# A change to a kernel

A Trainium2 kernel in raw Bass. Each change is traced through the code before it is run; then its result is given, and at the end why.

## The inputs

From the reference program:

~~~python
D_MODEL = 1024
BATCH = 1
SEQ = 512
DEPTH = 2
DEC_BATCH = 8
DEC_SEQ = 8
PAST_LEN = 4096
PAGE_SIZE = 128
N_MIXERS = 2
N_LAYERS_A = (DEPTH + 1) // 2
N_LAYERS_B = DEPTH // 2
PLE_DIM = 256
CONV_W = 4
D_RNN = 1536
N_BLOCKS_A = 6
BLOCK_A = D_RNN // N_BLOCKS_A
LRU_C = 8.0
INNER_M = 2 * D_MODEL
N_HEADS_M = 4
HEAD_DIM_M = INNER_M // N_HEADS_M
QKV_BLOCK = 4
N_QKV_BLOCKS = INNER_M // QKV_BLOCK
CHUNK_M = 64
D_FF = ((8 * D_MODEL + 3 * 256 - 1) // (3 * 256)) * 256
EPS = 1e-6
kernel_name = "hybrid_rglru_mlstm_decoder_step"
~~~

The reference program's inputs, by name, type and shape:

~~~text
x_prompt: float32 [1, 512, 1024]
x_sample: float32 [8, 8, 1024]
state_rglru_conv: float32 [1, 8, 3, 1536]
state_rglru_h: float32 [1, 8, 1536]
state_mlstm_conv: float32 [1, 8, 3, 2048]
state_mlstm_C: float32 [1, 8, 4, 512, 512]
state_mlstm_n: float32 [1, 8, 4, 512]
state_mlstm_m: float32 [1, 8, 4]
p_prompt: float32 [2, 1, 512, 256]
p_sample: float32 [2, 8, 8, 256]
norm_mix: float32 [2, 1024]
norm_ffn: float32 [2, 1024]
norm_final: float32 [1024]
rg_w_in: float32 [1, 1024, 3072]
rg_conv_w: float32 [1, 4, 1536]
rg_conv_b: float32 [1, 1536]
rg_w_r: float32 [1, 6, 256, 256]
rg_b_r: float32 [1, 1536]
rg_w_i: float32 [1, 6, 256, 256]
rg_b_i: float32 [1, 1536]
rg_lambda: float32 [1, 1536]
rg_w_out: float32 [1, 1536, 1024]
ml_w_in: float32 [1, 1024, 4096]
ml_conv_w: float32 [1, 4, 2048]
ml_conv_b: float32 [1, 2048]
ml_w_q: float32 [1, 512, 4, 4]
ml_w_k: float32 [1, 512, 4, 4]
ml_w_v: float32 [1, 512, 4, 4]
ml_w_gates: float32 [1, 6144, 8]
ml_b_gates: float32 [1, 8]
ml_norm: float32 [1, 2048]
ml_w_out: float32 [1, 2048, 1024]
ffn_w_up: float32 [2, 1024, 5632]
ffn_w_down: float32 [2, 2816, 1024]
ple_w_proj: float32 [2, 256, 1024]
ple_w_gate: float32 [2, 1024, 1024]
ple_b_gate: float32 [2, 1024]
~~~

## The kernel

This version passes the check below. Parts that the changes do not touch are left out, as marked.

~~~python
import itertools
from contextlib import ExitStack, contextmanager
import concourse.bass as bass
from concourse import mybir
F32 = mybir.dt.float32
F32R = mybir.dt.float32r
ALU = mybir.AluOpType
ACT = mybir.ActivationFunctionType
ds = bass.ds
P = 128
D_MODEL, SEQ, DEC_B, DEC_S = 1024, 512, 8, 8
N_STOK = DEC_B * DEC_S
GROUP_T = N_STOK // 2
T = SEQ + N_STOK
HALF_T = T // 2
HALF_TP = SEQ - HALF_T
D_RNN, INNER, D_FF, PLE = 1536, 2048, 2816, 256
CONV_W, TAIL = 4, 3
HEADS, HD = 4, 512
CX, CR, CI, CF = D_MODEL // P, D_RNN // P, INNER // P, D_FF // P
# ... lines 21 to 95 left out
PIECES = [(h + {"hn": -1, "next qs": 1, "next ks": 1}.get(name, 0), name.split()[-1], banks)
          for h in range(HEADS) for name, banks in head_order(h)] + [(HEADS - 1, "hn", (4,))]
BANKS = {(h, name): banks for h, name, banks in PIECES}
DONE = {(h, name): i + 1 for i, (h, name, _) in enumerate(PIECES)}
DIAG_USED = [max(DONE[h, name] for name in ("v4", "qt", "qs", "kt", "ks", "vs")) for h in range(HEADS)]
def at(h, name):
    return BANKS[h, name][0]
FREED = {(h, name, b): sum(b in banks for _, _, banks in PIECES[:i + 1])
         for i, (h, name, own) in enumerate(PIECES) for b in own}
PROBS_AT = [0, 512, 896, 1152, 1280]
TOKEN_TILES = [(i * P, min(P, T - i * P)) for i in range(-(-T // P))]
# ... lines 107 to 109 left out
        self.step, self.at, self.k, self.j, self.per = step, 0, 0, None, 0
# ... lines 111 to 134 left out
def hybrid_trunk(nc, I, O):
    ctx = ExitStack()
    with ctx:
        def sb_in(stack, name, shape, dt=F32):
            return stack.enter_context(nc.sbuf_tensor(name, shape, dt))
# ... lines 140 to 142 left out
        def sem(name, credit=0):
            s = ctx.enter_context(nc.semaphore(name))
            credits[id(s)] = credit
            return s
# ... lines 147 to 202 left out
        with ExitStack() as p1:
            above(p1, "weights1", 24)
            A_HI, A_LO = sb_in(p1, "A_HI", kb36, F32R), sb_in(p1, "A_LO", kb36, F32R)
# ... lines 206 to 222 left out
        with ExitStack() as pt:
# ... lines 224 to 227 left out
        with ExitStack() as p0:
# ... lines 229 to 243 left out
        with ExitStack() as pl:
            above(pl, "weightsl", 24 + 36)
            X_ROWS = sb_in(pl, "X_ROWS", [P, len(TOKEN_TILES), D_MODEL])
# ... lines 247 to 250 left out
        with ExitStack() as pj:
            above(pj, "weightsj", 24 + 36)
            P_PROJ = sb_in(pj, "P_PROJ", [P, CX, T])
        P_HI, P_LO = G_HI[:, CX - 2:CX, :], G_LO[:, CX - 2:CX, :]
        with ExitStack() as pf:
            above(pf, "weightsf", 24 + 70)
# ... lines 257 to 262 stand in the diff
            with ExitStack() as p2a:
                above(p2a, "inputs2", 36)
                XM_PAD = sb_in(p2a, "XM_PAD", [P, 2, WPAD + 1])
                CONV_OUT = sb_in(p2a, "CONV_OUT", [P, 2, WPAD + 1])
                GATE_W = sb_in(p2a, "GATE_W", [P, 3 * CI, 4, 8])
# ... lines 268 to 290 stand in the diff
        spare = RG_STATE_IN[:, :, :].rearrange("p c r -> p (c r)")
        rows_of = [SAMPLE_ROWS[:, :, :], spare[:, 0:3 * N_STOK].rearrange("p (k t) -> p k t", k=3)]
        KEY_SEL = spare[:, 3 * N_STOK:3 * N_STOK + 8].rearrange("p (g j) -> p g j", g=2)
# ... lines 294 to 299 stand in the diff
        psv = ps[:, :, :].rearrange("p (s m h) n -> p s m h n", s=2, m=2)
        raw_loaded = [sem(f"raw_loaded{i}") for i in range(4)]
        hi_ready = sem("hi_ready")
# ... lines 303 to 307 left out
        x_loaded = [sem(f"x_loaded{i}") for i in range(len(TOKEN_TILES))]
# ... lines 309 to 331 left out
        stored, y_stored, y_tile = sem("stored"), sem("y_stored"), [sem(f"y_tile{i}") for i in range(len(TOKEN_TILES))]
# ... lines 333 to 340 left out
        piece_done = sem("piece_done")
        bank_freed = [sem(f"bank{i}_freed") for i in range(8)]
# ... lines 343 to 345 left out
        v_stack_hi, kw_hi, k_sums = sem("v_stack_hi"), sem("kw_hi"), sem("k_sums")
        den_squared = sem("den_squared")
# ... lines 348 to 353 stand in the diff
        states_out, xf_ready = sem("states_out"), sem("xf_ready")
        G_MIX, G_FFN, C_RCW, C_RCB, C_BR, C_BI, C_LAM = 0, 16, 32, 80, 92, 104, 116
# ... lines 356 to 382 left out
        def _(sp):
# ... lines 384 to 490 left out
            with nc.allow_non_contiguous_dma(reason="small weights and gate vectors, once"):
                for i, name in enumerate(("ml_w_q", "ml_w_k", "ml_w_v")):
                    sp.dma_start(QKV_BLOCKS[:, i, 0:CI], I[name][0].rearrange("(c b) i o -> (b i) c o", c=CI)).then_inc(wqkv_loaded, 16)
                for i in range(4):
                    for m in range(3):
                        sp.dma_start(GATE_W[i:P:4, m * CI:m * CI + CI],
                                     I["ml_w_gates"][0, m * INNER:m * INNER + INNER].rearrange("(c b o) g -> b c (o g)", c=CI, o=4)
# ... lines 498 to 504 left out
            def o_job(m):
                for k in range(4):
                    slab(w_slab(ml_in, k, slice(INNER + m * 256, INNER + m * 256 + 256)))
            def load_c(n):
                slot, (u, half) = n % CSLOTS, divmod(n % (2 * UNITS), 2)
                g, kc = divmod(u, 4)
                b = 4 * g + 2 * half
                sp.wait_ge(c_stored[slot], 16 * (n // CSLOTS) + 16 * FIRST)
                sp.dma_start(C_HALVES[:, slot], I["state_mlstm_C"][0, b:b + 2, n // (2 * UNITS), kc * P:kc * P + P, :]
                             .rearrange("b p v -> p b v")).then_inc(c_loaded[slot], 16)
            def store_c(n):
                h, slot, (u, half) = n // (2 * UNITS), n % CSLOTS, divmod(n % (2 * UNITS), 2)
                g, kc = divmod(u, 4)
                b = 4 * g + 2 * half
                for bank in (4 + 2 * half, 5 + 2 * half):
# ... lines 520 to 531 stand in the diff
                    sp.wait_ge(bank_freed[bank], FREED[h - 1, name, bank])
                sp.wait_ge(piece_done, DONE[h - 1, "ds"])
                sp.dma_start(PROBS[:, 0:SEQ], ROWS_KEPT[h:h + 1, 0:SEQ].broadcast_to([P, SEQ])).then_inc(rows_spread, 16)
# ... lines 535 to 541 left out
            sp.dma_start(ROWS_KEPT[:, 0:T], MAX_ROW[:, :]).then_inc(rows_stored, 16)
            sp.dma_start(ROWS_KEPT[:, T:2 * T], EXP_ROW[:, :]).then_inc(rows_stored, 16)
            sp.dma_start(ROWS_KEPT[:, 2 * T:2 * T + N_STOK], OLD_W_ROW[:, :]).then_inc(rows_stored, 16)
            sp.wait_ge(rows_stored, 48)
            sp.dma_start(EXP_NEG_M[:, 0:SEQ], ROWS_KEPT[0:1, T:T + SEQ].broadcast_to([P, SEQ])).then_inc(rows_spread, 16)
            for h in range(HEADS):
                for v in range(2 * UNITS):
# ... lines 549 to 552 left out
                        o_job(0)
                    store_c(n)
                    if n and n - 1 + CSLOTS < HALVES:
# ... lines 556 to 563 stand in the diff
                if g:
                    for m in range(4, 8):
                        o_job(m)
                with loop(sp, 2, {lo_t: 8}) as j:
                    for m in range(2):
                        for k in range(4):
# ... lines 570 to 576 stand in the diff
                             (O["rg_h_s"].rearrange("l b d -> (l b) d"), RG_ROWS[24:32, :]),
                             (O["rg_conv_p"].rearrange("l b t d -> (l b t) d"), RG_ROWS[32:35, :]),
                             (O["rg_h_p"].rearrange("l b d -> (l b) d"), RG_ROWS[35:36, :]),
                             (O["ml_conv_s"].rearrange("l b t d -> (l b t) d"), ML_ROWS[0:24, :]),
                             (O["ml_conv_p"].rearrange("l b t d -> (l b t) d"), ML_ROWS[24:27, :]),
                             (O["ml_n_s"].rearrange("l b h (k p) -> (l b h k) p", p=P), N_ROWS[:, 0, :]),
                             (O["ml_n_p"].rearrange("l b h (k p) -> (l b h k) p", p=P), N_ROWS[0:16, 1, :])):
# ... lines 584 to 586 left out
            with nc.allow_non_contiguous_dma(reason="m, 36 numbers"):
                sp.dma_start(O["ml_m_p"].rearrange("l b h -> h (l b)"), M_OUT[:, 0:1]).then_inc(stored, 16)
                sp.dma_start(O["ml_m_s"].rearrange("l b h -> h (l b)"), M_OUT[:, 1:1 + DEC_B]).then_inc(stored, 16)
            for i, (t0, n) in enumerate(TOKEN_TILES):
                sp.wait_ge(y_tile[i], 2 if i in (0, 4) else 1)
                dst = O["y_prompt"][0, t0:t0 + n, :] if t0 < SEQ else O["y_sample"].rearrange("b t d -> (b t) d")
                sp.dma_start(dst, Y_ROWS[0:n, i, :]).then_inc(y_stored, 16)
            sp.wait_ge(stored, 16 * 10)
            sp.wait_ge(y_stored, 16 * len(TOKEN_TILES))
# ... lines 596 to 602 stand in the diff
            uses = [Tally(), Tally()]
            scans, ys = Tally(), Tally()
            phase = [0]
            def split_lo():
# ... lines 607 to 615 left out
                pool.tensor_tensor(W_LO[:, s], W_RAW[:, s], W_HI[:, s].bitcast(F32), ALU.subtract).then_inc(lo_ready, 1)
# ... lines 617 to 627 left out
            pool.memset(QKV_BLOCKS[:, :, CI:CI + 4, :], 0.0)
# ... lines 629 to 700 left out
            def g_lo(j, dst_h, dst_l, src):
                pool.tensor_tensor(dst_l[:, ds(j * 2, 2), :], src[:, :, :], dst_h[:, ds(j * 2, 2), :].bitcast(F32),
                                   ALU.subtract).then_inc(y_lo, 1)
# ... lines 704 to 772 left out
            pool.tensor_tensor(GATE_FOLD[:, 0:CI, 0:8], w[:, 0:CI], w[:, CI:2 * CI], ALU.add)
            pool.tensor_copy(GATE_FOLD[:, CI:2 * CI, 0:8], w[:, 2 * CI:3 * CI]).then_inc(et_ready, 1)
# ... lines 775 to 798 left out
            def key_tokens(h):
                bank = at(h, "ks")
                pool.wait_ge(bank_freed[bank], FREED[h, "ks", bank])
                pool.wait_ge(piece_done, DONE[h - 1, "nt"])
                for g in range(2):
                    t0 = SEQ + g * GROUP_T
                    for c in range(4):
                        ins = pool.tensor_copy(
# ... lines 807 to 812 stand in the diff
            v_stack(0)
            for h in range(HEADS):
                pool.wait_ge(exp_done, h + 1)
# ... lines 816 to 819 left out
                    key_tokens(h)
                if h + 1 < HEADS:
# ... lines 822 to 827 stand in the diff
                                   ALU.subtract).then_inc(y_lo, 1)
            misc.adv(STATE_JOBS)
# ... lines 830 to 848 left out
        def _(act):
# ... lines 850 to 858 left out
            def split_hi():
# ... lines 860 to 864 left out
                if isinstance(n, int) and n in SUM_SLABS:
# ... lines 866 to 869 left out
                    act.activation(SUM_HI[:, s], SUM_RAW[:, s], ACT.Copy).then_inc(hi_ready, 1)
# ... lines 871 to 875 left out
                act.activation(W_HI[:, s], W_RAW[:, s], ACT.Copy).then_inc(hi_ready, 1)
# ... lines 877 to 937 left out
            def xc_split(s):
# ... lines 939 to 943 left out
                act.activation(XC_HI[:, :, SEQ:T].rearrange("p m (b t) -> p m b t", b=DEC_B),
                               x[:, :, XB0:XB0 + DEC_B * SEG].rearrange("p m (b t) -> p m b t", b=DEC_B)[:, :, :, 0:DEC_S],
                               ACT.Copy).then_inc(xc_hi, 1)
# ... lines 947 to 980 left out
            def y_split(b):
                act.wait_ge(y_ready, b + 1)
                act.activation(Y_HI[:, 2 * b:2 * b + 2, :], Y_F32[:, :, :], ACT.Copy).then_inc(y_hi, 1)
# ... lines 984 to 1038 left out
            def sums_hi(layer, i):
                act.wait_ge(t_raw, 4 * layer + i + 1)
                act.activation(T_HI[:, 2 * i:2 * i + 2, :], TOKEN_SUMS[i % 2][:, :, :], ACT.Copy).then_inc(t_hi, 1)
            def first_product(layer, g, j):
                q = seven_number(layer, g, j)
                act.wait_ge(product_done, 4 * q + 1)
                act.activation(FIRST_PRODUCT[:, :], ps[:, seven_banks(g, j)[0][0], 0:HALF_T], ACT.Copy).then_inc(first_out, 1)
            def ffn(layer, gain, last_out, gh):
# ... lines 1047 to 1052 left out
                for g, (g0, gn) in enumerate(GROUPS):
                    for j in range(gn // 2):
# ... lines 1055 to 1082 left out
                        act.activation(gh[:, 2 * j:2 * j + 2, :], GATED[:, :, :], ACT.Copy).then_inc(y_hi, 1)
                    ks = gn // 2
                    lastg = g == len(GROUPS) - 1
                    if lastg:
                        act.wait_ge(misc_done, misc.adv() + FIRST)
                        act.activation(P_HI[:, :, 0:SEQ], ps[:, 0:4:2, 0:SEQ], ACT.Copy)
                        act.activation(P_HI[:, :, SEQ:T], ps[:, 1:4:2, 0:N_STOK], ACT.Copy).then_inc(pt_hi, 1)
# ... lines 1090 to 1097 left out
            def project(P_PROJ):
                for m in range(4):
# ... lines 1100 to 1103 left out
                    act.activation(pair4(P_PROJ[:, 2 * m:2 * m + 2, :]), psum4(s), ACT.Copy).then_inc(psum_freed[s], 1)
# ... lines 1105 to 1131 left out
            def last_ple(P_PROJ):
# ... lines 1133 to 1164 left out
                for i, c0 in ((0, 4 * P), (2, 0), (4, 4 * P)):
                    n = TOKEN_TILES[i][1]
                    act.wait_ge(gained, 9 + i)
                    act.activation(Y_ROWS[0:n, i, c0:], Y_ROWS[0:n, i, c0:], ACT.Copy, scale=RSTD_COLS[0:n, i:i + 1]).then_inc(y_tile[i], 1)
            ffn(0, G_FFN, A_HI, G_HI)
            ple(P_PROJ, G_MIX + 8, B_HI, 3)
            def ml_pads(n):
                if n:
                    act.wait_ge(conv_done, RG_N + n + FIRST)
                act.activation(XM_PAD[:, :, XB0:XB0 + DEC_B * SEG].rearrange("p m (b t) -> p m b t", b=DEC_B)[:, :, :, 0:TAIL],
                               ML_CONV_IN[:, 2 * n:2 * n + 2, :].rearrange("p m (b t) -> p m b t", b=DEC_B), ACT.Copy).then_inc(pads_ready, 1)
            def value(h, i):
                n, bank = TOKEN_TILES[i][1], at(h, f"v{i}")
                act.wait_ge(piece_done, DONE[h, f"v{i}"])
                act.activation(V_ROWS[0:n, i, :], ps[0:n, bank, :], ACT.Copy).then_inc(bank_freed[bank], 1)
            ml_pads(0)
            for n in range(8):
# ... lines 1182 to 1193 left out
                act.activation(ms, samples[:, :, :, TAIL:SEG], ACT.Copy).then_inc(xm_copied, 1)
                act.activation(ML_CONV_OUT[:, 2 * n:2 * n + 2, 0:24].rearrange("p m (b t) -> p m b t", b=DEC_B), samples[:, :, :, DEC_S:SEG], ACT.Copy)
                act.activation(ML_CONV_OUT[:, 2 * n:2 * n + 2, 24:27], XM_PAD[:, :, XB0 - TAIL:XB0], ACT.Copy).then_inc(tails_out, 1)
# ... lines 1197 to 1205 left out
                cp, cs = tight(XC[:, 2 * n:2 * n + 2, :])
                act.activation(cp, CONV_OUT[:, :, 0:SEQ], ACT.Silu)
                act.activation(cs, CONV_OUT[:, :, XB0:XB0 + DEC_B * SEG].rearrange("p m (b t) -> p m b t", b=DEC_B)[:, :, :, 0:DEC_S],
                               ACT.Silu).then_inc(xc_silu, 1)
            def query(h, c):
                bank = BANKS[h, "qt"][c]
                act.wait_ge(piece_done, DONE[h, "qt"])
                act.activation(Q_T[:, c, 0:SEQ], ps[:, bank, :], ACT.Copy).then_inc(bank_freed[bank], 1)
            def sample_columns(h, name, t):
                bank = at(h, name)
                act.wait_ge(piece_done, DONE[h, name])
                act.activation(t[:, :, SEQ:T], ps[:, bank, 0:4 * N_STOK].rearrange("p (c t) -> p c t", c=4), ACT.Copy)\
                    .then_inc(bank_freed[bank], 1)
            def value_stack(h):
                b0 = at(h, "vs")
                act.wait_ge(piece_done, DONE[h, "vs"])
                act.wait_ge(v_neg, 1)
                for g in range(2):
                    ins = act.activation(V_STACK[:, g, :], ps[:, b0 + g, :], ACT.Copy, scale=V_NEG[:, g, h:h + 1])
                ins.then_inc(v_stack_hi, 1)
            def key_stack(h):
                act.wait_ge(piece_done, DONE[h, "st"])
                act.wait_ge(lo_rows, 1)
                for g, bank in enumerate(BANKS[h, "st"]):
                    ins = act.activation(KW_STACK[:, g, :], ps[:, bank, :], ACT.Copy, scale=LO_ROWS[:, 0:1])
# ... lines 1231 to 1235 left out
            def weighted_keys(h):
                for i in range(4):
                    bank = at(h, f"r{i}")
# ... lines 1239 to 1244 stand in the diff
                act.activation(XC[:, 4 * h + v, 0:SEQ], ps[:, bank, :], ACT.Copy).then_inc(bank_freed[bank], 1)
            def sample_values(h, g):
                act.wait_ge(piece_done, DONE[h, f"n{g}"])
                act.activation(NUM_ROWS[:, g, :], ps[:, 0, :], ACT.Copy).then_inc(bank_freed[0], 1)
            def squares(h):
                act.wait_ge(bank_freed[at(h, "pv3")], FREED[h, "pv3", at(h, "pv3")])
                act.activation(Q_T[:, :, 0:SEQ], XC[:, 4 * h:4 * h + 4, 0:SEQ], ACT.Square).then_inc(squares_p, 1)
# ... lines 1252 to 1260 stand in the diff
                act.activation(SCALE_F[:, t0:t0 + n], SCALE_F[:, t0:t0 + n], ACT.Sqrt).then_inc(sd_ready, 1)
            def square_denominators(h):
                for name in ("den", "ds"):
                    bank = at(h, name)
                    act.wait_ge(bank_freed[bank], FREED[h, name, bank])
                act.activation(SCALE_F, DEN, ACT.Square, scale=EPS ** 0.5).then_inc(den_squared, 1)
            def prompt_normaliser(h):
                bank = at(h, "cn")
                act.wait_ge(piece_done, DONE[h, "cn"])
                act.activation(N_PROMPT[:, h, :], ps[:, bank, 0:4], ACT.Copy).then_inc(bank_freed[bank], 1)
            def sample_end(h):
# ... lines 1272 to 1275 left out
                act.wait_ge(piece_done, DONE[h, "nt"])
                act.activation(XC[:, 4 * h:4 * h + 4, SEQ:T], ps[:, bank, 0:4 * N_STOK].rearrange("p (v t) -> p v t", v=4), ACT.Copy)\
                    .then_inc(bank_freed[bank], 1)
                act.wait_ge(bank_freed[bank], FREED[h, "nt", bank])
                act.activation(N_Q[:, :, :], XC[:, 4 * h:4 * h + 4, SEQ:T], ACT.Square).then_inc(squares_s, 1)
            def gains(m):
                for c in range(2 * m, 2 * m + 2):
                    ins = act.activation(A_HI[:, c, :], X[:, c, :], ACT.Copy, scale=VECS1[:, G_MIX + 8 + c:G_MIX + 9 + c])
# ... lines 1284 to 1286 left out
            act.wait_ge(piece_done, DONE[0, "gates"])
            for hf in range(2):
                act.activation(SUMS[:, hf * HALF_T:hf * HALF_T + HALF_T], ps[:, 2 + hf, 0:HALF_T], ACT.Copy).then_inc(bank_freed[2 + hf], 1)
# ... lines 1290 to 1297 left out
            act.wait_ge(bank_freed[bank], FREED[0, "ks", bank])
            for g in range(2):
                t0 = SEQ + g * GROUP_T
                for c in range(4):
                    ins = act.activation(
# ... lines 1303 to 1308 stand in the diff
            link(act.activation(KEY_W_ROW[:, :], KEY_W_ROW[:, :], ACT.Exp))
            for g in range(2):
                ins = act.activation(
                    KEY_W_STACK[:, g, :].rearrange("p (j r t) -> p j r t", j=4, r=4)[:, :, 0:3, :],
                    KEY_W_ROW[:, SEQ + g * GROUP_T:SEQ + g * GROUP_T + GROUP_T].rearrange("p (j t) -> p j t", j=4)
                    .unsqueeze(2).broadcast_to([HEADS, 4, 3, DEC_S]), ACT.Copy)
            ins.then_inc(rows_ready, 1)
            key_stack(0)
            for h in range(HEADS):
                if h == 0:
                    bank = at(0, "sel2")
                    act.wait_ge(piece_done, DONE[0, "sel2"])
                    act.activation(SAMPLE_ROWS[:, :, :], ps[:, bank, 0:3 * N_STOK].rearrange("p (k t) -> p k t", k=3), ACT.Copy)\
# ... lines 1322 to 1324 left out
                else:
# ... lines 1326 to 1329 left out
                    value_stack(h)
                    value(h, 2)
# ... lines 1332 to 1337 stand in the diff
                        gains(1)
# ... lines 1339 to 1346 stand in the diff
                    gains(3)
                square_denominators(h)
# ... lines 1349 to 1363 left out
            for g in range(2):
# ... lines 1365 to 1368 left out
                with loop(act, 2, {**split_per(8), jobs: 8, uses[0]: 1, uses[1]: 1, blk: 2}) as j:
                    for m in range(2):
# ... lines 1371 to 1379 left out
                        act.activation(B_HI[:, ds(4 * j + 2 * m, 2), :], GATED[:, :, :], ACT.Copy).then_inc(y_hi, 1)
# ... lines 1381 to 1396 left out
        def _(dve):
# ... lines 1398 to 1403 left out
            def xn_lo(c0, gain, hi, lo):
                dve.wait_ge(xn_hi, hi_t.adv())
                if gain is None:
                    dve.tensor_tensor(lo[:, ds(c0, 2), :], X[:, ds(c0, 2), :], hi[:, ds(c0, 2), :].bitcast(F32),
                                      ALU.subtract).then_inc(xn_ready, 1)
                    return
                for m in range(2):
                    ins = dve.scalar_tensor_tensor(
                        lo[:, ds(c0 + m, 1), :], X[:, ds(c0 + m, 1), :], VECS1[:, ds(gain + c0 + m, 1)],
                        hi[:, ds(c0 + m, 1), :].bitcast(F32), ALU.mult, ALU.subtract)
                ins.then_inc(xn_ready, 1)
# ... lines 1415 to 1491 left out
            def rg_lo(s, k):
# ... lines 1493 to 1495 left out
                dve.tensor_tensor(W_LO[:, w], W_RAW[:, w], W_HI[:, w].bitcast(F32), ALU.subtract).then_inc(lo_dve, 1)
# ... lines 1497 to 1506 left out
            def rg_xc_lo(s):
# ... lines 1508 to 1512 left out
                dve.tensor_tensor(ls, xs, hs.bitcast(F32), ALU.subtract).then_inc(xc_ready, 1)
# ... lines 1514 to 1554 left out
            def rg_y_lo(b):
                dve.wait_ge(y_hi, b + 1)
                dve.tensor_tensor(Y_LO[:, 2 * b:2 * b + 2, :], Y_F32[:, :, :], Y_HI[:, 2 * b:2 * b + 2, :].bitcast(F32),
                                  ALU.subtract).then_inc(y_lo, 1)
# ... lines 1559 to 1626 left out
            def token_raw(layer, i):
# ... lines 1628 to 1632 left out
                dve.tensor_tensor(t[:, 3], x[:, 2], t[:, 1], ALU.subtract).then_inc(t_raw, 1)
            def token_lo(layer, i):
                raw = TOKEN_SUMS[i % 2][:, :, :]
                dve.wait_ge(t_hi, 4 * layer + i + 1)
                dve.tensor_tensor(T_LO[:, 2 * i:2 * i + 2, :], raw, T_HI[:, 2 * i:2 * i + 2, :].bitcast(F32),
                                  ALU.subtract).then_inc(t_ready, 1)
                dve.wait_ge(t_ready, 4 * layer + i + 1)
            def weight_sums(layer, g, j, s):
# ... lines 1641 to 1649 left out
                dve.tensor_tensor(s4, w12, s2, ALU.subtract).then_inc(sums_ready, 1)
            def sums_lo(layer, g, j, k):
                dve.wait_ge(hi_ready, seven_first(layer, g, j) + k + 1)
                dve.tensor_tensor(W_LO[:, k], W_RAW[:, k], W_HI[:, k].bitcast(F32), ALU.subtract)
                dve.tensor_tensor(SUM_LO[:, k], SUM_RAW[:, k], SUM_HI[:, k].bitcast(F32), ALU.subtract).then_inc(lo_dve, 1)
# ... lines 1655 to 1845 left out
            def key(h, c):
                bank = BANKS[h, "kt"][c]
                dve.wait_ge(piece_done, DONE[h, "kt"])
# ... lines 1849 to 1856 left out
            for c in range(2, 4):
                bank = BANKS[0, "qt"][c]
                dve.wait_ge(piece_done, DONE[0, "qt"])
# ... lines 1860 to 1862 left out
            dve.wait_ge(piece_done, DONE[0, "gate_rows"])
# ... lines 1864 to 1868 left out
            dve.wait_ge(bank_freed[2], FREED[0, "gate_rows", 2])
# ... lines 1870 to 1885 left out
            dve.tensor_tensor(b8(KEY_W_ROW[:, SEQ:T]), b8(A_ROW[:, SEQ:T]), bc8(MAX_ROW[:, SEQ + DEC_S - 1:T:DEC_S]),
                              ALU.subtract).then_inc(t1_ready, 1)
            dve.tensor_scalar(HEAD_SEL[:, :], ONES[0:HEADS, :], IDENT[0:HEADS, 0:1], None, ALU.mult).then_inc(sel_ready, 1)
            def square_mean(h, name, c0, t0, n):
                bank = at(h, name)
                dve.wait_ge(piece_done, DONE[h, name])
                dve.wait_ge(den_squared, h + 1)
                scale = SCALE_F[:, t0:t0 + n]
                dve.scalar_tensor_tensor(scale, ps[:, bank, c0:c0 + n], 1.0 / HD, scale, ALU.mult, ALU.add).then_inc(bank_freed[bank], 1)
# ... lines 1895 to 1902 left out
            def decay_exponents(h):
                if h == 0:
                    bank = at(0, "sel0")
                    dve.wait_ge(piece_done, DONE[0, "sel0"])
# ... lines 1907 to 1910 left out
                    dve.wait_ge(bank_freed[bank], FREED[h, "sel0", bank])
                    dve.wait_ge(bank_freed[at(0, "sel2")], FREED[h, "sel2", at(0, "sel2")])
# ... lines 1913 to 1921 left out
            def old_queries(h):
                bank = at(h, "qs")
                dve.wait_ge(bank_freed[bank], FREED[h, "qs", bank])
# ... lines 1925 to 1936 left out
            def scores(h, name, i, c0):
                bank = at(h, name)
                dve.wait_ge(piece_done, DONE[h, name])
# ... lines 1940 to 1950 left out
            def update(h, u):
                g, kc = divmod(u, 4)
                dve.wait_ge(piece_done, DONE[h, f"u{u}"])
# ... lines 1954 to 1958 left out
            def key_sums(h):
                for i in range(4):
                    bank = at(h, f"r{i}")
                    dve.wait_ge(bank_freed[bank], FREED[h, f"r{i}", bank])
                link(dve.tensor_tensor(SUMS[:, 0:SEQ], K_WEIGHTED[:, 0, :], K_WEIGHTED[:, 1, :], ALU.add))
                link(dve.tensor_tensor(SUMS[:, 0:SEQ], SUMS[:, 0:SEQ], K_WEIGHTED[:, 2, :], ALU.add))
                dve.tensor_tensor(SUMS[:, 0:SEQ], SUMS[:, 0:SEQ], K_WEIGHTED[:, 3, :], ALU.add).then_inc(k_sums, 1)
# ... lines 1966 to 1970 left out
            def sample_denominators(h):
                bank = at(h, "ds")
                dve.wait_ge(piece_done, DONE[h, "ds"])
# ... lines 1974 to 1978 left out
                dve.wait_ge(bank_freed[bank], FREED[h, "ds", bank])
            def prompt_denominators(h):
# ... lines 1981 to 1983 left out
                dve.wait_ge(piece_done, DONE[h, "den"])
                link(dve.scalar_tensor_tensor(DEN[:, 0:SEQ], ps[:, bank, :], -1.0, EXP_NEG_M[:, 0:SEQ], ALU.mult, ALU.max))
                dve.tensor_tensor(DEN[:, 0:SEQ], ps[:, bank, :], DEN[:, 0:SEQ], ALU.max).then_inc(bank_freed[bank], 1)
                dve.wait_ge(bank_freed[bank], FREED[h, "den", bank])
            bank = at(0, "cols")
            dve.wait_ge(piece_done, DONE[0, "cols"])
# ... lines 1990 to 1992 left out
            dve.wait_ge(bank_freed[bank], FREED[0, "cols", bank])
            dve.wait_ge(lo_rows, 1)
            dve.tensor_scalar(V_NEG[:, :, :], KEY_WEIGHTS[:, :, :], LO_ROWS[:, 1:2], None, ALU.mult).then_inc(v_neg, 1)
            for h in range(HEADS):
# ... lines 1997 to 2006 left out
                else:
                    add_squares(h - 1, N_Q[:, :, :], squares_s, sums_s)
# ... lines 2009 to 2020 left out
                    if h == HEADS - 1:
                        xn_lo(0, G_MIX + 8, A_HI, A_LO)
# ... lines 2023 to 2029 left out
                update(h, 5)
                square_mean(h, "hp", 0, 0, SEQ)
# ... lines 2032 to 2043 stand in the diff
            def states():
                for s, srcs in ((0, ((RG_ROWS[:, :].rearrange("p (b n) -> p b n", b=3), ps[0:36, 0:3, :]),
                                     (N_ROWS[:, 0, :], ps[:, 3, 0:P]), (N_ROWS[0:16, 1, :], ps[0:16, 3, P:2 * P]))),
                                (1, ((ML_ROWS[:, :].rearrange("p (b n) -> p b n", b=4), ps[0:27, 4:8, :]),))):
                    dve.wait_ge(misc_done, misc.adv() + FIRST)
# ... lines 2049 to 2055 stand in the diff
                    dve.nop().then_inc(psum_freed[s], 1)
            for g in range(2):
                if g:
# ... lines 2059 to 2076 left out
                with loop(dve, 2, {jobs: 8, uses[0]: 1, uses[1]: 1, **({hi_t: 2, sq_sum: 2} if g else {})}) as j:
                    for m in range(2):
                        add_to_x(4, m, 4 * j + 2 * m, bool(g))
                        if g:
                            xn_lo(4 * j + 2 * m, G_FFN + 8, A_HI, A_LO)
                            add_squares_of_x()
            ffn(1, A_HI, A_LO)
            last_ple(P_PROJ)
        @block.tensor
        def _(pe):
# ... lines 2087 to 2370 left out
            def take(h, name):
                for b in BANKS[h, name]:
                    if FREED[h, name, b] > 1:
                        pe.wait_ge(bank_freed[b], FREED[h, name, b] - 1)
            def done(h, name, ins):
                taken[0] += 1
                assert DONE[h, name] == taken[0], (h, name)
                ins.then_inc(piece_done, 1)
# ... lines 2379 to 2444 left out
            def first_scores(h):
                for name in ("qt", "kt"):
                    for bank in BANKS[h, name]:
                        pe.wait_ge(bank_freed[bank], FREED[h, name, bank])
# ... lines 2449 to 2454 left out
            def scores_2s(h):
# ... lines 2456 to 2458 left out
                for name in ("qs", "ks"):
                    pe.wait_ge(bank_freed[at(h, name)], FREED[h, name, at(h, name)])
# ... lines 2461 to 2463 left out
            def unit(h, u):
                g, kc = divmod(u, 4)
# ... lines 2466 to 2470 left out
                for half in range(2):
                    pe.wait_ge(c_loaded[(n + half) % CSLOTS], 16 * ((n + half) // CSLOTS + 1))
# ... lines 2473 to 2477 left out
                if u == 0:
                    for name in ("st", "vs"):
                        for bank in BANKS[h, name]:
                            pe.wait_ge(bank_freed[bank], FREED[h, name, bank])
# ... lines 2482 to 2486 left out
            def weighted(h, v, between=None):
                bank = at(h, f"pv{v}")
                if v == 0:
                    for name in ("sc0", "sc13", "sc2s"):
                        pe.wait_ge(bank_freed[at(h, name)], FREED[h, name, at(h, name)])
                take(h, f"pv{v}")
                for i in range(4):
                    ins = pe.matmul(ps[:, bank, i * P:SEQ], V_ROWS[:, i, v * P:v * P + P], PROBS[:, PROBS_AT[i]:PROBS_AT[i + 1]],
# ... lines 2495 to 2504 left out
            def sample_sums(h, part):
                bank = at(h, "ds")
                if part == 0:
# ... lines 2508 to 2510 left out
                    for c in range(4):
                        pe.matmul(ps[:, bank, 0:N_STOK], ONES[:, :], N_Q[:, c, :], start=False, stop=c == 3)
                else:
                    for kb in range(2 * part - 2, 2 * part):
                        for g in range(2):
                            c0 = N_STOK + 8 * kb + 4 * g
                            ins = pe.matmul(ps[:, bank, c0:c0 + 4], KW_STACK[:, g, kb * P:kb * P + P].bitcast(F32), KEY_SEL[:, g, :],
# ... lines 2518 to 2530 stand in the diff
                take(h, "cn")
                pe.wait_ge(k_sums, h + 1)
                for kc in range(4):
                    ins = pe.matmul(ps[:, bank, kc:kc + 1], SUMS[:, kc * P:kc * P + P], ONES[:, 0:1], start=True, stop=True)
                done(h, "cn", ins)
            def state_and_numerators(h):
                bank, nbank = at(h, "cp3"), at(h, "nt")
# ... lines 2538 to 2544 stand in the diff
                        take(h, "nt")
                        pe.wait_ge(bank_freed[0], FREED[h, "n1", 0])
                    c0 = v * N_STOK
                    pe.matmul(ps[:, nbank, c0:c0 + N_STOK], V_ROWS[0:N_STOK, 4, v * P:v * P + P], own_probs[h % 2], start=True, stop=False, skip_group_check=True)
# ... lines 2549 to 2561 left out
            gates(XM, CI, (0, 4, 8), xm_copied)
# ... lines 2563 to 2565 left out
            gates(XM, CI, (12,), xm_copied)
# ... lines 2567 to 2639 left out
            def states():
                use(0)
                pe.wait_ge(bank_freed[at(HEADS - 1, "ds")], FREED[HEADS - 1, "ds", at(HEADS - 1, "ds")])
                pe.wait_ge(bank_freed[at(HEADS - 1, "cn")], FREED[HEADS - 1, "cn", at(HEADS - 1, "cn")])
# ... lines 2644 to 2652 left out
            for g in range(2):
                if g:
                    states()
                if g == 0:
                    for b in range(4):
                        pe.wait_ge(bank_freed[b], max(n for (_, _, at), n in FREED.items() if at == b))
                    job(0, 4, chunks(A_HI, A_LO), lambda i: pe.wait_ge(xn_ready, 16 + i + 1), hi_first=True)
                    square_sum(HEADS - 1, "hn", HALF_T, N_STOK, N_Q[:, 0, :], sums_s)
                    pe.wait_ge(bank_freed[7], FREED[HEADS - 1, "u7", 7])
# ... lines 2662 to 2685 left out
    arrays, ins, outs = {}, {}, {}
# ... lines 2687 to 2689 left out
        ins[name] = nc.dram_tensor(f"in_{name}_dram", a.shape, _mybir.dt.from_np(a.dtype), kind="ExternalInput").ap()
# ... lines 2691 to 2695 left out
~~~

## The check

Each version is built for the chip and then run in the instruction-level simulator with its race detector on. The run must end, and the outputs must be finite and agree with the reference within bounds. A version can fail by a data race, a semaphore race, a deadlock, NaN or inf, wrong values, a read of memory that it has not written, or a refusal by the build. The simulator fills memory that was never written with NaN and refuses most reads of bytes that still belong to an earlier tile.

## Change 1, to the kernel above

~~~diff
--- before.py
+++ after.py
@@ -257,6 +257,8 @@
             Y_ROWS = sb_in(pf, "Y_ROWS", [P, len(TOKEN_TILES), D_MODEL])
         with ExitStack() as p2:
             above(p2, "weights2", 24)
+            with ExitStack() as p2h:
+                V_HI = sb_in(p2h, "V_HI", [P, CI, T], F32R)
             XM_XC = sb_in(p2, "XM_XC", [P, 2 * CI, T])
             XM = XM_XC[:, 0:CI, :]
             XC = XM_XC[:, CI:2 * CI, :]
@@ -268,23 +270,30 @@
                 GATE_FOLD = sb_in(p2a, "GATE_FOLD", [P, 2 * CI, 32])
             K_T = sb_in(p2, "K_T", [P, 4, T])
             Q_T = sb_in(p2, "Q_T", [P, 4, T])
+            with ExitStack() as p2v:
+                V_LO = sb_in(p2v, "V_LO", [P, len(TOKEN_TILES), HD], F32R)
             V_ROWS = sb_in(p2, "V_ROWS", [P, len(TOKEN_TILES), HD])
             V_STACK = sb_in(p2, "V_STACK", [P, 2, HD], F32R)
             V_TOKENS = sb_in(p2, "V_TOKENS", [P, 2, 4, P])
+            with ExitStack() as p2k:
+                K_LO = sb_in(p2k, "K_LO", [P, 4, HD], F32R)
             K_WEIGHTED = sb_in(p2, "K_WEIGHTED", [P, 4, HD])
             KW_STACK = sb_in(p2, "KW_STACK", [P, 2, HD], F32R)
             PROBS = sb_in(p2, "PROBS", [P, PROBS_AT[-1]])
-            C_PROMPT = sb_in(p2, "C_PROMPT", [P, 4, HD])
+            C_PROMPT = sb_in(p2, "C_PROMPT", [P, 2, HD])
+            N_Q = sb_in(p2, "N_Q", [P, 4, N_STOK])
+            HEAD_SEL = sb_in(p2, "HEAD_SEL", [HEADS, P])
+            with ExitStack() as p2r:
+                sb_in(p2r, "run_rows_room", [P, T])
+                EXP_ROW = sb_in(p2r, "EXP_ROW", [HEADS, T])
+                MAX_ROW = sb_in(p2r, "MAX_ROW", [HEADS, T])
+            K_HI = sb_in(p2, "K_HI", [P, 4, HD], F32R)
             QKV_DIAG = sb_in(p2, "QKV_DIAG", [P, 3, 4, P])
             K_TOKENS = sb_in(p2, "K_TOKENS", [P, 2, 4, P])
             PROBS_S = sb_in(p2, "PROBS_S", [N_STOK, N_STOK])
-            EXP_ROW = sb_in(p2, "EXP_ROW", [HEADS, T])
-            MAX_ROW = sb_in(p2, "MAX_ROW", [HEADS, T])
             OLD_W_ROW = sb_in(p2, "OLD_W_ROW", [HEADS, N_STOK])
-            HEAD_SEL = sb_in(p2, "HEAD_SEL", [HEADS, P])
             SAMPLE_ROWS = sb_in(p2, "SAMPLE_ROWS", [P, 3, N_STOK])
             Q_OLD = sb_in(p2, "Q_OLD", [P, 4, DEC_B, 32])
-            N_Q = sb_in(p2, "N_Q", [P, 4, N_STOK])
             SUMS = sb_in(p2, "SUMS", [P, T])
         NUM_ROWS = K_TOKENS[:, :, :, :].rearrange("p g c n -> p g (c n)")
         EXP_NEG_M, DEN, SCALE_F = SQUARE_SUM[:, 0, :], SQUARE_SUM[:, 1, :], SQUARES[:, 1, :]
@@ -294,6 +303,8 @@
         own_probs = [PROBS_S[:, :], spare[0:N_STOK, 3 * N_STOK + 8:4 * N_STOK + 8]]
         V_NEG = LO_BITS
         ROWS_KEPT = nc.dram_tensor("rows_kept", [HEADS, 2 * T + N_STOK], F32).ap()
+        def v_hi(h, i):
+            return V_HI[:, 4 * h + i, 0:SEQ]
         def old_w(h):
             return rows_of[h % 2][:, 2, :]
         ps = ctx.enter_context(nc.psum_tensor("ps", [P, 8, 512], F32))
@@ -348,6 +359,7 @@
         v_neg, rows_stored, rows_spread = sem("v_neg"), sem("rows_stored"), sem("rows_spread")
         squares_p, squares_s, sums_p, sums_s = sem("squares_p"), sem("squares_s"), sem("sums_p"), sem("sums_s")
         cp_stored = [sem("cp_stored0"), sem("cp_stored1")]
+        v_high, k_high, v_low, k_low = sem("v_high"), sem("k_high"), sem("v_low"), sem("k_low")
         c_loaded = [sem(f"c_loaded{i}") for i in range(CSLOTS)]
         c_stored = [sem(f"c_stored{i}", 16 * FIRST) for i in range(CSLOTS)]
         sd_ready, h_done = sem("sd_ready"), sem("h_done")
@@ -520,12 +532,10 @@
                     sp.wait_ge(bank_freed[bank], FREED[h, f"u{u}", bank])
                 sp.dma_start(O["ml_C_s"][0, b:b + 2, h, kc * P:kc * P + P, :].rearrange("b p v -> p b v"),
                              C_HALVES[:, slot]).then_inc(c_stored[slot], 16)
-            def store_cp(h, half):
-                for kc in (2 * half, 2 * half + 1):
-                    bank = BANKS[h, f"cp{kc}"][0]
-                    sp.wait_ge(bank_freed[bank], FREED[h, f"cp{kc}", bank])
-                sp.dma_start(O["ml_C_p"][0, 0, h, 256 * half:256 * half + 256, :].rearrange("(k p) v -> p k v", p=P),
-                             C_PROMPT[:, 2 * half:2 * half + 2, :]).then_inc(cp_stored[half], 16)
+            def store_cp(h, kc):
+                bank = BANKS[h, f"cp{kc}"][0]
+                sp.wait_ge(bank_freed[bank], FREED[h, f"cp{kc}", bank])
+                sp.dma_start(O["ml_C_p"][0, 0, h, P * kc:P * kc + P, :], C_PROMPT[:, kc % 2, :]).then_inc(cp_stored[kc % 2], 16)
             def spread_rows(h):
                 for name in ("den", "ds"):
                     bank = at(h - 1, name)
@@ -556,8 +566,9 @@
                         load_c(n - 1 + CSLOTS)
                     if v == 11 and h + 1 < HEADS:
                         spread_rows(h + 1)
-                store_cp(h, 0)
-                store_cp(h, 1)
+                    if v in (10, 12, 14):
+                        store_cp(h, v // 2 - 5)
+                store_cp(h, 3)
             for m in range(1, 4):
                 o_job(m)
             for g in range(2):
@@ -570,7 +581,7 @@
                             slab(w_slab(ml_out, 4 * g + k, ds(j * 512 + m * 256, 256)))
             load_p(1, h_done, 2 * HEADS)
             for half in range(2):
-                sp.wait_ge(cp_stored[half], 16 * HEADS)
+                sp.wait_ge(cp_stored[half], 32 * HEADS)
             sp.dma_start(GAIN_ROW[:, :], I["norm_final"].rearrange("(o d) -> o d", o=1).broadcast_to([P, D_MODEL])).then_inc(gain_loaded, 16)
             sp.wait_ge(states_out, 4)
             for dst, src in ((O["rg_conv_s"].rearrange("l b t d -> (l b t) d"), RG_ROWS[0:24, :]),
@@ -596,7 +607,7 @@
             for slot in range(CSLOTS):
                 sp.wait_ge(c_stored[slot], 16 * len(range(slot, HALVES, CSLOTS)) + 16 * FIRST)
             for half in range(2):
-                sp.wait_ge(cp_stored[half], 16 * HEADS)
+                sp.wait_ge(cp_stored[half], 32 * HEADS)
         @block.gpsimd
         def _(pool):
             slabs, step, conv_t, sq_t, misc = Tally(), Tally(), Tally(), Tally(), Tally()
@@ -807,6 +818,17 @@
                             K_TOKENS[:, g, c, :].rearrange("p (j r t) -> p j r t", j=4, r=4),
                             K_T[:, c, t0:t0 + GROUP_T].rearrange("p (j t) -> p j t", j=4).unsqueeze(2).broadcast_to([P, 4, 4, DEC_S]))
                 ins.then_inc(k_stack_in, 1)
+            def keys_lo(h):
+                pool.wait_ge(k_sums, h + 1)
+                for i in range(4):
+                    pool.wait_ge(k_high, 4 * h + i + 1)
+                    ins = pool.tensor_tensor(K_LO[:, i, :], K_WEIGHTED[:, i, :], K_HI[:, i, :].bitcast(F32), ALU.subtract)
+                ins.then_inc(k_low, 1)
+            def values_lo(h):
+                pool.wait_ge(v_high, h + 1)
+                pool.wait_ge(piece_done, DONE[h, "pv3"])
+                for i in range(4):
+                    pool.tensor_tensor(V_LO[:, i, :], V_ROWS[:, i, :], v_hi(h, i).bitcast(F32), ALU.subtract).then_inc(v_low, 1)
             blocks(0)
             pool.wait_ge(xm_copied, 2)
             pool.wait_ge(slab_used, slabs.now() + 2 * RING)
@@ -822,6 +844,8 @@
                     pool.wait_ge(piece_done, DIAG_USED[h])
                     blocks(h + 1)
                     v_stack(h + 1)
+                keys_lo(h)
+                values_lo(h)
             def small_lo(j, dst_h, dst_l):
                 pool.wait_ge(y_hi, ys.adv())
                 pool.tensor_tensor(dst_l[:, ds(j, 2), :], GATED[:, :, :], dst_h[:, ds(j, 2), :].bitcast(F32),
@@ -1239,6 +1263,16 @@
                     act.wait_ge(piece_done, DONE[h, f"r{i}"])
                     act.activation(K_WEIGHTED[:, i, :], ps[:, bank, :], ACT.Copy, scale=KEY_COLS[:, i, h + 4:h + 5])\
                         .then_inc(bank_freed[bank], 1)
+            def values_hi(h):
+                for i in range(4):
+                    bank = at(h, f"v{i}")
+                    act.wait_ge(bank_freed[bank], FREED[h, f"v{i}", bank])
+                    ins = act.activation(v_hi(h, i), V_ROWS[:, i, :], ACT.Copy)
+                ins.then_inc(v_high, 1)
+            def key_hi(h, i):
+                bank = at(h, f"r{i}")
+                act.wait_ge(bank_freed[bank], FREED[h, f"r{i}", bank])
+                act.activation(K_HI[:, i, :], K_WEIGHTED[:, i, :], ACT.Copy).then_inc(k_high, 1)
             def prompt_values(h, v):
                 bank = at(h, f"pv{v}")
                 act.wait_ge(piece_done, DONE[h, f"pv{v}"])
@@ -1252,9 +1286,9 @@
             def prompt_state(h, kc):
                 bank = at(h, f"cp{kc}")
                 act.wait_ge(piece_done, DONE[h, f"cp{kc}"])
-                if h:
-                    act.wait_ge(cp_stored[kc // 2], 16 * h)
-                act.activation(C_PROMPT[:, kc, :], ps[:, bank, :], ACT.Copy).then_inc(bank_freed[bank], 1)
+                if h or kc > 1:
+                    act.wait_ge(cp_stored[kc % 2], 32 * h + 16 * (kc // 2))
+                act.activation(C_PROMPT[:, kc % 2, :], ps[:, bank, :], ACT.Copy).then_inc(bank_freed[bank], 1)
             def root_mean(h, name, t0, n):
                 bank = at(h, name)
                 act.wait_ge(bank_freed[bank], FREED[h, name, bank])
@@ -1303,6 +1337,7 @@
                         K_TOKENS[:, g, c, :].rearrange("p (j r t) -> p j r t", j=4, r=4),
                         K_T[:, c, t0:t0 + GROUP_T].rearrange("p (j t) -> p j t", j=4).unsqueeze(2).broadcast_to([P, 4, 4, DEC_S]), ACT.Copy)
             ins.then_inc(k_stack_in, 1)
+            values_hi(0)
             act.wait_ge(t1_ready, 1)
             act.activation(EXP_ROW[:, :], M_ROW[:, :], ACT.Exp, scale=-1.0)
             act.activation(OLD_W_ROW[:, :], OLD_W_ROW[:, :], ACT.Exp)
@@ -1332,6 +1367,7 @@
                     key_stack(h)
                     value(h, 3)
                     value(h, 4)
+                    values_hi(h)
                     root_mean(h - 1, "hn", SEQ, N_STOK)
                     if h == HEADS - 1:
                         gains(0)
@@ -1339,8 +1375,11 @@
                 weighted_keys(h)
                 if h == HEADS - 1:
                     gains(2)
+                if h == 0:
+                    act.wait_ge(rows_stored, 48)
                 for v in range(4):
                     prompt_values(h, v)
+                    key_hi(h, v)
                 sample_values(h, 0)
                 squares(h)
                 if h == HEADS - 1:
@@ -2032,12 +2071,12 @@
                 if h == HEADS - 1:
                     xn_lo(2, G_MIX + 8, A_HI, A_LO)
                 update(h, 6)
-                if h == HEADS - 1:
-                    xn_lo(4, G_MIX + 8, A_HI, A_LO)
                 update(h, 7)
                 if h + 1 < HEADS:
                     decay_exponents(h + 1)
                 else:
+                    dve.wait_ge(piece_done, DONE[h, "cp3"])
+                    xn_lo(4, G_MIX + 8, A_HI, A_LO)
                     xn_lo(6, G_MIX + 8, A_HI, A_LO)
                 normalise(h, 0, SEQ, 2 * h + 1)
             add_squares(HEADS - 1, N_Q[:, :, :], squares_s, sums_s)
@@ -2049,7 +2088,7 @@
                     uses[s].adv()
                     for dst, src in srcs:
                         for half in range(2):
-                            dve.wait_ge(cp_stored[half], 16 * HEADS)
+                            dve.wait_ge(cp_stored[half], 32 * HEADS)
                         dve.tensor_copy(dst, src).then_inc(states_out, 1)
                     so[0] += len(srcs)
                     dve.wait_ge(states_out, so[0])
@@ -2518,13 +2557,30 @@
                                             start=True, stop=True)
                     if part == 2:
                         done(h, "ds", ins)
+            def state_passes(h, kc, i, bank, parts):
+                keys = slice(kc * P, kc * P + P)
+                for part in parts:
+                    k, v = ((K_HI[:, i, keys], v_hi(h, i)), (K_LO[:, i, keys], v_hi(h, i)),
+                            (K_HI[:, i, keys], V_LO[:, i, :]))[part]
+                    ins = pe.matmul(ps[:, bank, :], k, v, start=i == 0 and part == 0, stop=i == 3 and part == 2)
+                return ins
             def prompt_state(h, kc, between=None):
                 bank = at(h, f"cp{kc}")
+                if kc == 0:
+                    pe.wait_ge(v_high, h + 1)
+                    pe.wait_ge(k_high, 4 * h + 4)
                 take(h, f"cp{kc}")
                 for i in range(4):
-                    ins = pe.matmul(ps[:, bank, :], K_WEIGHTED[:, i, kc * P:kc * P + P], V_ROWS[:, i, :], start=i == 0, stop=i == 3)
+                    ins = state_passes(h, kc, i, bank, (0, 1, 2) if kc else (0,))
                     if between and i < 3:
                         between(i)
+                if kc == 0:
+                    pe.wait_ge(k_low, h + 1)
+                    for i in range(4):
+                        state_passes(h, 0, i, bank, (1,))
+                    for i in range(4):
+                        pe.wait_ge(v_low, 4 * h + i + 1)
+                        ins = state_passes(h, 0, i, bank, (2,))
                 done(h, f"cp{kc}", ins)
             def prompt_sums(h):
                 bank = at(h, "cn")
@@ -2538,7 +2594,7 @@
                 take(h, "cp3")
                 own = IDENT[:, :].rearrange("p (j x) -> p j x", j=4)[:, :, 0:DEC_S]
                 for v in range(4):
-                    ins = pe.matmul(ps[:, bank, :], K_WEIGHTED[:, v, 3 * P:4 * P], V_ROWS[:, v, :], start=v == 0, stop=v == 3)
+                    ins = state_passes(h, 3, v, bank, (0, 1, 2))
                     if v == 3:
                         done(h, "cp3", ins)
                     if v == 0:
~~~

### Trace

1. Hunks in order.
- p2h: `V_HI` [P,16,576] F32R, closed at once, so `XM_XC` starts on its bytes.
- p2v, p2k: `V_LO` under `V_ROWS`, `K_LO` under `K_WEIGHTED`. `C_PROMPT` shrinks to 2 slots; `N_Q`, `HEAD_SEL` move; p2r holds `run_rows_room`, `EXP_ROW`, `MAX_ROW` under the new `K_HI`.
- `v_hi(h, i)` is `V_HI[:, 4h+i, 0:512]`.
- Semaphores `v_high`, `k_high`, `v_low`, `k_low`.
- `store_cp` per kc, slot kc%2; calls at v = 10, 12, 14 and after the loop.
- Three waits on `cp_stored` go to `32 * HEADS`.
- Pool: `keys_lo`, `values_lo`, called at the end of each head.
- ACT: `values_hi`, `key_hi`, the new `prompt_state` wait, a `rows_stored` wait at h = 0.
- DVE: `xn_lo(4)` moves behind `DONE[h, "cp3"]`.
- PE: `state_passes`, three passes per chunk for cp0 to cp3.

2. Layout. `V_HI` is 16·576·4 = 36864 bytes, exactly `XM`. `V_LO` is 10240 bytes, exactly `V_ROWS`; `K_LO` is 8192, exactly `K_WEIGHTED`. p2r takes 3·2304 = 6912 bytes, inside the 8192 of `K_HI`. Removed: 4096 from `C_PROMPT` and 4608 of the two rows; added: 8192. The net is 512 bytes less. The peak inside p2h and p2r lies below the final top. Space does not grow.

3. `cp_stored`. Each head stores kc 0, 2 on semaphore 0 and kc 1, 3 on semaphore 1, 32 per head each, 128 in all, matching `32 * HEADS`. ACT waits `32 * h + 16 * (kc // 2)`: h=0, kc=2 waits 16 (store of cp0); h=1, kc=0 waits 32 (cp2 of head 0); h=3, kc=3 waits 112 (cp1 of head 3). Can two stores share a semaphore in flight? The next store on a slot waits for `bank_freed` from a copy that itself waited for the full count of the earlier store. Each wait has one meaning.

4. Order on SP. `store_cp(h, 0)` at v=10, cp1 at v=12, cp2 at v=14. SP blocks until cp0 is evacuated, before it issues the later `store_c` and `load_c`. Does cp0 need a unit whose load lies behind v=10? `head_order` and `CSLOTS` are left out, so this cycle cannot be traced.

5. `K_HI` over `EXP_ROW` and `MAX_ROW`. The DMAs to `ROWS_KEPT` read both rows; ACT waits `rows_stored` 48 before the first `key_hi(0, 0)`. Three DMAs share the semaphore, and 48 is the full total. DVE reads `MAX_ROW` into `KEY_W_ROW` before `t1_ready`, which ACT waits for. `K_HI[:, 0]` is bytes 0 to 2047, in `run_rows_room`; the name points at a row allocated elsewhere at that place, whose lines are left out. Other readers of the two rows are not printed.

6. `K_HI` and `K_LO`. `key_hi(h, i)` waits for the `bank_freed` increment of its own engine's `K_WEIGHTED` write, which orders that read. `keys_lo` overwrites `K_WEIGHTED` in place under the name `K_LO`. Its remaining reader is `key_sums`, closed by `pool.wait_ge(k_sums, h + 1)`. One `k_low` increment on the last of four Pool instructions, all on the same partitions; PE waits `k_low >= h+1`. In the next head `weighted_keys(h+1)` rewrites those bytes and `key_hi(h+1)` rewrites `K_HI`. PE pieces complete in program order by the Trainium skill's "TensorE: Matmul & The Clock Gate", so `DONE[h+1, "r{i}"]` covers cp3 of head h if r follows it in `PIECES`; the old code's cp3 read `K_WEIGHTED` and depended on that same order. Pool's reads are covered through `k_low` into cp0. The order closes on that wait chain.

7. `V_LO` over `V_ROWS`. `values_lo` waits `v_high` and `DONE[h, "pv3"]`, then writes chunks 0 to 3. `weighted` reads chunks 0 to 3 through pv3; `state_and_numerators` reads only chunk 4, which `V_LO` leaves alone. `value(h+1, i)` rewrites `V_ROWS[:, i]` after `DONE[h+1, "v{i}"]`. Does every v piece of head h+1 follow cp3 of head h? `PIECES` shifts only `hn`, `next qs`, `next ks`, so v pieces belong to their own head's list and follow all of head h's list.

8. Deadlock in cp0. PE in `prompt_state(h, 0)` waits `k_high >= 4h+4`; ACT gives the fourth increment after `prompt_values(h, 3)`, which needs `DONE[h, "pv3"]`, so pv3 must precede cp0 on PE. PE then waits `k_low`, which needs `k_sums` from DVE and Pool past `blocks(h+1)` and `v_stack(h+1)`, which wait `DIAG_USED[h]`, pieces early in head h. The place of `key_sums` on DVE and the lines of `v_stack` are left out. The printed waits form no cycle.

9. `V_HI` over `XM`. `values_hi(h)` writes `XM[:, 4h+i, 0:512]`. Who reads `XM` chunks 4h to 4h+3? The value projections of head h, the `vs` stack input, and `gates(XM, CI, (0, 4, 8), xm_copied)` with `(12,)`. `values_hi` waits per chunk only for `bank_freed` of `v{i}`. For h ≥ 1 it follows `value(h, 4)` on ACT, so all v pieces are done, and `value_stack(h)` waited for `vs`. For h = 0 it stands after the `K_TOKENS` copies; earlier on ACT stands `act.wait_ge(piece_done, DONE[0, "gates"])`, closing the gates reads. The write of chunk 0 waits for v0 only, while v1 to v4 also read `XM` chunk 0; ACT has waited for `FREED[0, "ks"]` first, and where `value(0, i)` is issued is left out. Since ACT itself gives those `bank_freed` increments, `value(0, 0..3)` must stand earlier in its program, so v0 to v3 are done. v4 and the sample stack use token columns 512 to 575, which `v_hi` does not write. No overlap remains.

10. The moved `xn_lo(4)`. `A_LO` belongs to p1, `above(..., 24)`, the same base as p2. `A_HI`, `A_LO` are 36 KiB each by the name `kb36`, so `A_HI` lies on `XM`, now `V_HI`. `gains(0..3)` on ACT write `A_HI` chunks 0 to 7 in the last head. As [P, 8, 576] fp32 the first 8 chunks cover `XM` chunks 0 to 7, heads 0 and 1, long done. If `A_LO` begins 18 KiB on, chunks 4 to 7 of `A_LO` are `XM` chunks 12 to 15, `v_hi(3, ·)`. That fits the diff: `xn_lo(4)` and `xn_lo(6)` now wait `DONE[h, "cp3"]`, the last reader. `xn_lo(0)`, `xn_lo(2)` then cover chunks 8 to 11, head 2, finished. `kb36` itself is left out. The `hi_t` tally order 0, 2, 4, 6 is unchanged.

11. Operands. ACT copies fp32 to F32R as for `V_STACK`; Pool subtracts SBUF to SBUF with an F32R output and a bitcast input, as for `W_LO`; no PSUM on Pool. Both matmul operands are F32R, output [128, 512] fills one bank. `start` is set only at i=0, part 0; `stop` at i=3, part 2, the last matmul in both orders: 12 matmuls per group. `between` work and `nt` use other banks as before. The dropped lo·lo term is negligible.

12. Weighing. No printed line gives a certain fault. Counts agree, space shrinks, each alias has a wait. The riskiest access is Pool's in-place `V_LO` write, closed by `pool.wait_ge(piece_done, DONE[h, "pv3"])`, with `K_HI` over the rows next. A possible deadlock around cp0 or a race on the p2r bytes rests on omitted lines. The forecast is a pass.

Verdict before the run: it passes the check (chance of passing: 62 in 100).

### Result

The version passed the check. It also gave the right result on a Trainium2 chip.

## Why change 1 passed

A near version read memory that it had not written, or went out of bounds:

~~~text
RuntimeError: Attempt to read data for sbuf tensor K_LO (id: 118) accessed memory that's potentially conflicting with
  - K_WEIGHTED (line 139, 
~~~

From that version to this one:

~~~diff
--- before.py
+++ after.py
@@ -823,5 +823,5 @@
                 for i in range(4):
                     pool.wait_ge(k_high, 4 * h + i + 1)
-                    ins = pool.tensor_tensor(K_LO[:, i, :], K_LO[:, i, :].bitcast(F32), K_HI[:, i, :].bitcast(F32), ALU.subtract)
+                    ins = pool.tensor_tensor(K_LO[:, i, :], K_WEIGHTED[:, i, :], K_HI[:, i, :].bitcast(F32), ALU.subtract)
                 ins.then_inc(k_low, 1)
             def values_lo(h):
@@ -829,5 +829,5 @@
                 pool.wait_ge(piece_done, DONE[h, "pv3"])
                 for i in range(4):
-                    pool.tensor_tensor(V_LO[:, i, :], V_LO[:, i, :].bitcast(F32), v_hi(h, i).bitcast(F32), ALU.subtract).then_inc(v_low, 1)
+                    pool.tensor_tensor(V_LO[:, i, :], V_ROWS[:, i, :], v_hi(h, i).bitcast(F32), ALU.subtract).then_inc(v_low, 1)
             blocks(0)
             pool.wait_ge(xm_copied, 2)
~~~

The tightest place is the two aliases. `K_LO` is allocated in `p2k`, which closes at once, so it lies on `K_WEIGHTED` (8192 bytes each); `V_LO` lies on `V_ROWS` the same way (10240 bytes each). The rule comes from the check and the message: the simulator refuses most reads, under one tensor's name, of bytes last written under another. ACT writes the keys as `K_WEIGHTED[:, i, :]`. This version reads them under that name: `pool.tensor_tensor(K_LO[:, i, :], K_WEIGHTED[:, i, :], K_HI[:, i, :].bitcast(F32), ALU.subtract)`. `K_LO` is first written there and read by PE only after `pe.wait_ge(k_low, h + 1)`.

The near version took `K_LO[:, i, :].bitcast(F32)` as input before any write under `K_LO`, and the message names that pair, `K_LO` against `K_WEIGHTED`. Its `values_lo` had the same form with `V_LO`; the message does not name it, likely because `keys_lo` comes first on Pool. The addresses are equal in both forms, so the refusal is likely the simulator's alone (no chip run of the near version is shown).

The in-place overwrites are ordered by `pool.wait_ge(k_sums, h + 1)`, the `k_high` waits, `v_high` and `DONE[h, "pv3"]`.

The trace in hindsight. The forecast was right. Steps 6 and 7 decided it: they found the in-place writes and the waits that order them, but did not note that the input must carry the writer's name, the point the near version broke. Step 9 asserts without a printed line that "the sample stack use token columns 512 to 575": which `XM` columns feed `V_TOKENS` is left out, so "No overlap remains" was not shown, though nothing printed contradicts it. Steps 4, 5, 8 and 10 rested on left-out lines, step 10 on a guess at `kb36`. Step 10 also contradicts itself: if `A_HI` is 36 KiB, `A_LO`, allocated right after it, begins 36 KiB on and lies on `XC`; it begins 18 KiB on, over `XM` chunks 8 to 15, only if `A_HI` is [P, 8, 576], which is 18432 bytes. The pass settles, for the simulated run, the cp0 deadlock doubt and the p2r overlap.

To carry over. When a change lays a new tensor over another's bytes for an in-place hi/lo split, check that each read uses the name under which those bytes were last written, and that every earlier reader of the old name is waited for before the overwrite.
